# A change to a kernel

A Trainium2 kernel in raw Bass. Each change is traced through the code before it is run; then its result is given, and at the end why.

## The inputs

From the reference program:

~~~python
D_MODEL = 2048
BATCH = 1
SEQ = 128
DEPTH = 1
DEC_BATCH = 1
DEC_SEQ = 128
PAST_LEN = 128
GRID_W = 64
GLA_W = D_MODEL // 2
CONV_W = D_MODEL - GLA_W
GLA_HEADS = 4
DV_HEAD = GLA_W // GLA_HEADS
DK_HEAD = DV_HEAD // 2
GLA_DK = GLA_HEADS * DK_HEAD
GATE_RANK = 16
GATE_TAU = 16.0
CHUNK = 64
CONV_K = 31
N_EXPERTS = 16
N_GROUPS = 4
EXPERTS_PER_GROUP = N_EXPERTS // N_GROUPS
TOP_K = 2
MOE_FF = D_MODEL // 2
EXPERT_BLOCK = 128
DEEPNORM_ALPHA = (2 * DEPTH) ** 0.25
DEEPNORM_BETA = (8 * DEPTH) ** -0.25
EPS = 1e-5
V_START = 2 * GLA_DK
V_END = V_START + GLA_W
SPLIT_POINTS = (GLA_DK, 2 * GLA_DK, V_END, V_END + GLA_W, V_END + GLA_W + GATE_RANK, V_END + GLA_W + 2 * GATE_RANK)
IN_COLS = SPLIT_POINTS[-1] + 2 * CONV_W
kernel_name = 'hybrid_gla_conformer_moe_diffusion_step'
~~~

The reference program's inputs, by name, type and shape:

~~~text
x_prompt: float32 [1, 128, 2048]
x_sample: float32 [1, 128, 2048]
state_gla: float32 [1, 1, 2, 4, 128, 256]
c: float32 [1, 2048]
c_ctx: float32 [2048]
w_mod: float32 [1, 2048, 12288]
b_mod: float32 [1, 12288]
w_in: float32 [1, 2048, 5152]
w_gate_up: float32 [1, 2, 16, 512]
b_gate: float32 [1, 2, 512]
gla_norm_g: float32 [1, 1024]
w_dw: float32 [1, 31, 1024]
b_dw: float32 [1, 1024]
conv_ln_g: float32 [1, 1024]
conv_ln_b: float32 [1, 1024]
w_out: float32 [1, 2048, 2048]
ln1_g: float32 [1, 2048]
ln1_b: float32 [1, 2048]
ln2_g: float32 [1, 2048]
ln2_b: float32 [1, 2048]
w_router: float32 [2048, 16]
b_router: float32 [16]
w_e_gate: float32 [1, 16, 2048, 1024]
w_e_up: float32 [1, 16, 2048, 1024]
w_e_down: float32 [1, 16, 1024, 2048]
~~~

## The kernel

This version passes the check below. Parts that the changes do not touch are left out, as marked.

~~~python
from contextlib import ExitStack
import concourse.bass as bass
from concourse import mybir
ALU = mybir.AluOpType
ACT = mybir.ActivationFunctionType
F32 = mybir.dt.float32
I32 = mybir.dt.int32
U32 = mybir.dt.uint32
AX = mybir.AxisListType
P = 128
G = 2
D = 2048
KT = D // P
BANK = 512
NQ = D // BANK
HEADS, DK, DV = 4, 128, 256
HALF = 64
CAP = 128
ONE, TWO = 32, 64
CONV_W = 1024
CC = CONV_W // P
TAPS, PAD = 31, 15
RANK = 16
NE, NGRP, PER = 16, 4, 4
FF = 1024
FT = FF // P
EPS = 1e-5
ALPHA = 2.0 ** 0.25
TAU = 16.0
QSCALE = DK ** -0.5
SLOTS = 8
UNIT = 2048
SEG_UNITS = KT
PASS_UNITS = 8
PASSES_IN = 5
PASS_COL = (4128, 3104, 0, 1024, 2048)
Z_COL = 3072
GATE_BANKS = {1: (1, 2), 0: (2, 3)}
U_BANKS = (5, 6, 0, 5)
BACK_BANKS = ((6, 0), (1, 6))
H2T_BANKS = (0, 1, 2, 5)
STEP_UNITS = 24
PRE_UNITS = 6 * SEG_UNITS + (PASSES_IN + 2) * PASS_UNITS
MAX_EXTRA = G * P * 2 // (CAP + 1)
NSTEP = NE + MAX_EXTRA
C_ID, C_INCF, C_RESTF, C_INCB, C_RESTB, C_BEFORE, C_ONES, C_IOTA, C_SEL = [P * i for i in range(9)]
C_SUM = C_SEL + 8 * P
C_KEY = C_SUM + 2
C_J = C_KEY + 32
C_EXP = C_J + 16 * MAX_EXTRA
C_OFF = C_EXP + NSTEP + 1
C_END = C_OFF + NSTEP + 1
def hybrid_step(nc, x_prompt, x_sample, state_gla, c, c_ctx, w_mod, b_mod, w_in, w_gate_up, b_gate,
# ... lines 54 to 56 left out
    with ExitStack() as ctx:
        def sb(name, shape, dt=F32):
            return ctx.enter_context(nc.sbuf_tensor(name, shape, dt))
        scratch = nc.dram_tensor("rows_scratch", (3, G, D), F32).ap()
        def sem(name):
            return ctx.enter_context(nc.semaphore(name))
        ps = [ctx.enter_context(nc.psum_tensor(f"bank{i}", [P, BANK], F32)) for i in range(8)]
        ring = sb("ring", [P, SLOTS, UNIT])
        xres = sb("xres", [P, G, D])
        hT = sb("hT", [P, KT, G * P])
        arena = sb("arena", [P, 5 * 2048])
        work = sb("work", [P, 10720])
        const = sb("const", [P, C_END])
        modrow = sb("modrow", [P, 4, BANK])
        lnrow = sb("lnrow", [P, 2, BANK])
        condT = sb("condT", [P, KT, 32])
        gcol = sb("gcol", [P, 3, CC])
        tapT = sb("tapT", [P, CC, 32])
        wr = sb("wr", [P, KT, NE])
        br = sb("br", [P, NE])
        bcol = sb("bcol", [P, 2, NQ, NQ])
        modcol = sb("modcol", [P, 2, NQ, NQ, 2])
        decay = sb("decay", [P, 2, 2, HEADS])
        small = sb("small", [P, 64])
        stats = sb("stats", [P, G, NQ, 6])
# ... lines 82 to 84 left out
        def part(t, at, *dims):
            n = 1
            for d in dims:
                n *= d
            v = t[:, at:at + n]
            if len(dims) == 2:
                return v.rearrange("p (a b) -> p a b", a=dims[0])
            if len(dims) == 3:
                return v.rearrange("p (a b c) -> p a b c", a=dims[0], b=dims[1])
            return v
        qk = part(arena, 0, G, 1024)
        vv = part(arena, 2048, G, 1024)
        rs = part(arena, 4096, G, 1024)
        uu = part(arena, 6144, G, 1024)
# ... lines 99 to 105 left out
        posb = part(arena, 6144, D)
        rows = arena[0:88, 8192:8192 + P]
        h2 = part(arena, 0, G, D)
        acc = part(arena, 4096, G, D)
        g2b = part(arena, 0, G, D)
        g1b = part(arena, 4096, G, D)
        yf = part(arena, 8192, D)
        kTt = part(work, 0, 2, HEADS, P)
# ... lines 114 to 119 left out
        UW = P + 2 * PAD
# ... lines 121 to 126 left out
        XT = part(work, 0, KT, CAP)
        hs = part(work, 2048, 2, BANK)
        hh = part(work, 3072, 2, BANK)
        lng = part(work, 4096, D)
        lnb = part(work, 6144, D)
# ... lines 132 to 138 left out
        wselT = part(work, 10240, G, P)
# ... lines 140 to 142 left out
        before = const[:, C_BEFORE:C_BEFORE + P]
        ones = const[:, C_ONES:C_ONES + P]
        iota = const[:, C_IOTA:C_IOTA + P]
        pick = lambda g, q: const[:, C_SEL + (2 * q + g) * P:C_SEL + (2 * q + g + 1) * P]
        key4 = const[:, C_KEY:C_KEY + 32]
        slot = [sem(f"slot{i}") for i in range(SLOTS)]
        used = sem("weights_used")
        s_zero = sem("zeroed")
        s_const, s_rows, s_tap, s_wz, s_wgu, s_s0, s_wr, s_bmod, s_ln, s_lnb, s_ln2 = [
# ... lines 152 to 160 left out
        seg_out, seg_add, seg_dve = [sem(n) for n in ("seg_out", "seg_added", "seg_evacuated")]
# ... lines 162 to 173 left out
        m_ev, half_out, ln_v, ln_s, xn_rdy, h2_rdy, h2T_ps, h2T_v, h2T_s, lg_ps = [sem(n) for n in (
            "m_evacuated", "out_proj_prompt", "ln1_var", "ln1_sd", "x_normed", "h2_ready", "h2T_ps", "h2T_dve", "h2T_act", "logits_ps")]
        lmax, lexp, sel_rdy, rk_ps, tab_rdy = [sem(n) for n in (
            "logit_max", "logit_exp", "selected", "rank_ps", "steps_ready")]
        dch, ach = sem("dve_chain"), sem("act_chain")
        st_sel, st_gath, st_wTp, st_wN, st_xv, st_cmb, st_add = [sem(n) for n in (
            "step_selected", "step_gather_ps", "step_wT_ps", "step_wT", "step_x", "step_combine_ps", "step_added")]
        bk_a, bk_v, bk_hTp, bk_hT, bk_y = [sem(n) for n in (
            "block_gate", "block_up", "block_hT_ps", "block_hT", "block_y")]
        places_rdy = sem("places_ready")
        x1_rdy, added, g2_ps, g2_ev, t_var, t_sd, t_nrm, t_gain, out_s = [sem(n) for n in (
            "x1_ready", "all_steps_added", "g2_ps", "g2_evacuated", "tail_var", "tail_sd", "tail_normed", "tail_gained", "out_done")]
        t_out = [sem("y_prompt_ready"), sem("y_sample_ready")]
        pch = sem("pool_chain")
        wmod2, win2, wout2 = w_mod[0], w_in[0], w_out[0]
        def pass_bank(p, i):
            return (4 * p + i) % 7
        def pass_end(p):
            return 2 * SEG_UNITS + PASS_UNITS + 2 * PASS_UNITS * p - (1 if p else 0)
        def seg_slice(q):
            return slice(32 * q, 32 * q + 32)
        def for_steps(eng, head, one, two, four):
            eng.wait_ge(tab_rdy, 1)
            with nc.Fori(0, NSTEP, 1, engines=bass.OrderedEngineSet([eng.engine]), head_slot={eng.engine: 0}) as t:
                go = eng.value_load(steps[0:1, 3, bass.ds(t, 1)], min_val=0, max_val=1)
                with eng.If(go > 0):
                    size = eng.value_load(steps[0:1, 1, bass.ds(t, 1)], min_val=1, max_val=3)
                    head(t)
                    with eng.If(size < 2):
                        one(t)
                    with eng.If(size == 2):
                        two(t)
                    with eng.If(size > 2):
                        four(t)
                    eng.wait_ge(tab_rdy, 2)
        block = ctx.enter_context(nc.Block())
        @block.sync
        def _(sp):
            n = 0
            def unit(dst, src):
                nonlocal n
                if n >= SLOTS:
                    sp.wait_ge(used, n - SLOTS + 1)
                sp.dma_start(dst, src).then_inc(slot[n % SLOTS], 16)
                n += 1
            def segment(s, kts=range(KT)):
                for kt in kts:
                    unit(ring[:, n % SLOTS, :], wmod2[kt * P:(kt + 1) * P, s * D:(s + 1) * D])
            def first_mod(qb):
                for s in range(2):
                    for u in range(4):
                        unit(ring[:, n % SLOTS, :].rearrange("p (i n) -> p i n", i=4),
                             wmod2[u * 512:(u + 1) * 512, s * D + qb * BANK:s * D + (qb + 1) * BANK]
                             .rearrange("(i p) n -> p i n", i=4))
            def wide_pass(w, col, us=range(PASS_UNITS), seg=None, kt0=0):
                for i, u in enumerate(us):
                    unit(ring[:, n % SLOTS, :].rearrange("p (i n) -> p i n", i=2),
                         w[u * 256:(u + 1) * 256, col:col + 1024].rearrange("(i p) n -> p i n", i=2))
                    if seg is not None:
                        segment(seg, [kt0 + i])
            first_mod(0)
            for qb in range(1, NQ):
                first_mod(qb)
                wide_pass(win2, PASS_COL[0], (2 * qb - 2, 2 * qb - 1))
            wide_pass(win2, PASS_COL[0], (6, 7))
            for p in range(1, PASSES_IN):
                wide_pass(win2, PASS_COL[p], seg=2 + (p - 1) // 2, kt0=8 * ((p - 1) % 2))
            segment(4)
            wide_pass(wout2, 0)
            wide_pass(wout2, 1024)
            segment(5)
            def expert(t, e):
                for i in range(STEP_UNITS):
                    sl = i % SLOTS
                    r = i // 2
                    if i < 16:
                        w = w_e_gate if i % 2 == 0 else w_e_up
                        src = w[0, e, r * 256:(r + 1) * 256, :].rearrange("(i p) n -> p i n", i=2)
                        dst = ring[:, sl, :].rearrange("p (i n) -> p i n", i=2)
                    else:
                        src = w_e_down[0, e, (i - 16) * P:(i - 15) * P, :]
                        dst = ring[:, sl, :]
                    sp.wait_ge(used, t * STEP_UNITS + (PRE_UNITS + i - SLOTS + 1))
                    sp.dma_start(dst, src).then_inc(slot[sl], 16)
            with sp.Fori(0, PER) as a:
                with sp.Fori(0, NGRP) as b:
                    expert(a * NGRP + b, b * PER + a)
            sp.wait_ge(tab_rdy, 2)
            with sp.Fori(0, MAX_EXTRA) as j:
                go = sp.value_load(steps[0:1, 3, bass.ds(j + NE, 1)], min_val=0, max_val=1)
                eo = sp.value_load(steps[0:1, 0, bass.ds(j + NE, 1)], min_val=0, max_val=NE - 1)
                with sp.If(go > 0):
                    expert(j + NE, eo)
        @block.gpsimd
        def _(pool):
            for t in (condT[:, :, :], modrow[:, :, :], lnrow[:, :, :], wgu, attnT, uT):
                nc.gpsimd.memset(t, 0.0).then_inc(s_zero, 1)
            nc.gpsimd.memset(zT, 1.0).then_inc(s_zero, 1)
            def gates(g):
                for d in range(2):
                    pool.wait_ge(gate_out, 4 * (1 - g) + 2 * d + 2)
                    nc.gpsimd.tensor_tensor(gg[:, g, d, :], gg[:, g, d, :], grelu[:, d, :], ALU.add).then_inc(gate_rdy, 1)
            def add_segment(s):
                pool.wait_ge(seg_out, s - 1)
                nc.gpsimd.tensor_tensor(modrow[:, s - 2, :], modrow[:, s - 2, :], segrow, ALU.add).then_inc(seg_add, 1)
            gates(1)
            pool.wait_ge(s_bmod, 32)
            add_segment(2)
            gates(0)
            add_segment(3)
            pool.wait_ge(ln_v, 2)
            nc.gpsimd.memset(acc, 0.0).then_inc(st_add, 8)
            pool.wait_ge(xn_rdy, 2)
            pool.wait_ge(s_lnb, 32)
            pool.wait_ge(tab_rdy, 2)
            for g in range(G):
                nc.gpsimd.tensor_tensor(xres[:, g, :], xres[:, g, :], lng, ALU.mult).then_inc(pch, 1)
            for g in range(G):
                pool.wait_ge(pch, g + 1)
                nc.gpsimd.tensor_tensor(xres[:, g, :], xres[:, g, :], lnb, ALU.add).then_inc(x1_rdy, 1)
            for g in range(G):
                pool.wait_ge(x1_rdy, g + 1)
                nc.gpsimd.tensor_scalar(xres[:, g, :], xres[:, g, :], ALPHA, None, ALU.mult).then_inc(pch, 1)
            pool.wait_ge(s_ln2, 32)
            pool.wait_ge(t_nrm, 1)
            nc.gpsimd.tensor_tensor(acc[:, 0, :], acc[:, 0, :], lng, ALU.mult).then_inc(t_gain, 1)
            pool.wait_ge(t_gain, 1)
            nc.gpsimd.tensor_tensor(acc[:, 0, :], acc[:, 0, :], lnb, ALU.add).then_inc(t_out[0], 1)
        @block.scalar
        def _(act):
            n = 0
            def link(ins):
                nonlocal n
                n += 1
                ins.then_inc(ach, 1)
                act.wait_ge(ach, n)
# ... lines 310 to 353 left out
            def gates(g, banks):
                if g == 0:
                    act.wait_ge(gate_rdy, 2)
                for d in range(2):
                    dst = gg[:, g, d, :]
                    act.wait_ge(gate_ps, 2 * (1 - g) + d + 1)
                    nc.scalar.activation(grelu[:, d, :], ps[banks[d]][:, :], ACT.Relu, scale=-1.0).then_inc(gate_out, 1)
                    link(nc.scalar.activation(dst, ps[banks[d]][:, :], ACT.Abs))
                    link(nc.scalar.activation(dst, dst, ACT.Exp, scale=-1.0))
                    nc.scalar.activation(dst, dst, ACT.Ln, bias=ones[:, 0:1]).then_inc(gate_out, 1)
# ... lines 364 to 379 left out
            def keep(place, signal):
                for g in range(G):
                    act.dma_start(scratch[place, g].rearrange("(q j) -> q j", q=NQ),
                                  modrow[g:97 + g:32, place, :]).then_inc(signal, 16)
            def broadcast(dst, place, signal):
                for g in range(G):
                    act.dma_start(dst[:, g, :], scratch[place, g].partition_broadcast(P)).then_inc(signal, 16)
# ... lines 387 to 444 left out
            for g in range(G):
                nc.scalar.activation(rt[:, 1, g * NE:(g + 1) * NE], rt[:, 0, g * NE:(g + 1) * NE], ACT.Exp,
                                     bias=small[:, 44 + g:45 + g], accum_out=small[:, 48 + g:49 + g]).then_inc(lexp, 1)
            def head(t):
                pass
            def up_done(t):
                act.wait_ge(used, t * STEP_UNITS + (PRE_UNITS + 16))
            def down_done(t):
                act.wait_ge(used, t * STEP_UNITS + (PRE_UNITS + 24))
            def one(t):
                up_done(t)
                nc.scalar.copy(hs[:, 0, :], ps[0][:, :]).then_inc(bk_a, 1)
                act.wait_ge(bk_hTp, t * 2 + 1)
                nc.scalar.activation(hs[:, 1, 0:256], ps[4][:, 0:256], ACT.Silu).then_inc(bk_a, 1)
                down_done(t)
                nc.scalar.copy(yf[:, 0:BANK], ps[6][:, :]).then_inc(bk_y, 4)
            def two(t):
                up_done(t)
                nc.scalar.activation(hs[:, 0, :], ps[0][:, :], ACT.Silu).then_inc(bk_a, 2)
                down_done(t)
                nc.scalar.copy(yf[:, 0:BANK], ps[5][:, :]).then_inc(bk_y, 2)
            def four(t):
                up_done(t)
                for hf in range(2):
                    nc.scalar.activation(hs[:, hf, :], ps[hf][:, :], ACT.Silu).then_inc(bk_a, 1)
                down_done(t)
                for q in range(2):
                    nc.scalar.copy(yf[:, q * BANK:(q + 1) * BANK], ps[4 + q][:, :]).then_inc(bk_y, 1)
            for_steps(act, head, one, two, four)
            act.wait_ge(x1_rdy, 2)
            act.dma_start(lng, ln2_g[0].partition_broadcast(P)).then_inc(s_ln2, 16)
            act.dma_start(lnb, ln2_b[0].partition_broadcast(P)).then_inc(s_ln2, 16)
            for j in range(G * NQ):
                g, q = divmod(j, NQ)
                act.wait_ge(g2_ps, j + 1)
                nc.scalar.copy(g2b[:, g, q * BANK:(q + 1) * BANK], ps[j][:, :]).then_inc(g2_ev, 1)
            for g in range(G):
                act.wait_ge(t_var, g + 1)
                nc.scalar.activation(small[:, 40 + g:41 + g], small[:, 37 + 2 * g:38 + 2 * g], ACT.Sqrt,
                                     bias=small[:, 63:64]).then_inc(t_sd, 1)
            act.wait_ge(t_out[0], 1)
            act.dma_start(y_prompt[0], acc[:, 0, :]).then_inc(out_s, 16)
            for i in range(2):
                cs = slice(i * D // 2, (i + 1) * D // 2)
                act.wait_ge(t_out[1], i + 1)
                act.dma_start(y_sample[0, :, cs], acc[:, 1, cs]).then_inc(out_s, 16)
            act.wait_ge(out_s, 48)
        @block.tensor
        def _(pe):
            n = 0
            mm = nc.tensor.matmul
            tr = nc.tensor.transpose
            def arrive():
                pe.wait_ge(slot[n % SLOTS], 16 * (n // SLOTS + 1))
# ... lines 499 to 506 left out
            def seg_units(bank, kts):
                nonlocal n
                for kt in kts:
                    arrive()
                    for q in range(NQ):
                        last = mm(ps[bank][seg_slice(q), :], condT[:, kt, :],
                                  ring[:, n % SLOTS, q * BANK:(q + 1) * BANK], start=(kt == 0), stop=(kt == KT - 1))
                    last.then_inc(used, 1)
                    n += 1
# ... lines 516 to 537 left out
            def wide_pass(bank, us=range(PASS_UNITS), before=None, after=None):
                nonlocal n
                for u in us:
                    arrive()
                    for i in range(2):
                        kt = 2 * u + i
                        for k in range(4):
                            if before and kt == 0:
                                before(k)
                            g, hf = divmod(k, 2)
                            last = mm(ps[bank[k]][:, :], hT[:, kt, g * P:(g + 1) * P],
                                      ring[:, n % SLOTS, i * 1024 + hf * BANK:i * 1024 + (hf + 1) * BANK],
                                      start=(kt == 0), stop=(kt == KT - 1))
                    last.then_inc(used, 1)
                    n += 1
                    if after:
                        after(u)
# ... lines 555 to 584 left out
            def gates(g, banks):
                for d in range(2):
                    mm(ps[banks[d]][:, :], zT[:, g * P:(g + 1) * P], wgu[:, d, :], start=True, stop=True).then_inc(gate_ps, 1)
# ... lines 588 to 641 left out
            def segment_part(k):
                seg_units(0, range((0, 3, 6, 9, 12)[k], (3, 6, 9, 12, 16)[k]))
# ... lines 644 to 741 left out
            def logits(g):
                if g == 0:
                    pe.wait_ge(s_wr, 32)
                pe.wait_ge(h2T_v, 2 * (g + 1))
                pe.wait_ge(h2T_s, 2 * (g + 1))
                for kt in range(KT):
                    last = mm(ps[4][:, g * NE:(g + 1) * NE], hT[:, kt, g * P:(g + 1) * P], wr[:, kt, :],
                              start=(kt == 0), stop=(kt == KT - 1))
                last.then_inc(lg_ps, 1)
# ... lines 751 to 771 left out
            seg_units(3, range(8, 10))
            logits(1)
            seg_units(3, range(10, 11))
            seg_units(3, range(11, 16))
            pe.wait_ge(sel_rdy, 1)
            s_g = [rt[:, 8, 0:NE], rt[:, 8, NE:2 * NE]]
            mm(ps[5][:, 0:NE], before, s_g[0], start=True, stop=True)
            mm(ps[5][:, NE:2 * NE], before, s_g[1], start=True, stop=False)
            mm(ps[5][:, NE:2 * NE], ones, s_g[0], start=False, stop=True)
            mm(ps[5][:, 32:48], ones, s_g[0], start=True, stop=False)
            last = mm(ps[5][:, 32:48], ones, s_g[1], start=False, stop=True)
            last.then_inc(rk_ps, 1)
            def unit_in(t, i):
                pe.wait_ge(slot[i % SLOTS], t * 48 + 16 * (PRE_UNITS // SLOTS + i // SLOTS + 1))
            def head(t):
                pe.wait_ge(st_sel, t + 1)
                for kt in range(KT):
                    if kt % 4 == 0:
                        pe.wait_ge(st_add, t * 8 + (kt // 4 + 1))
                    for g in range(G):
                        last = mm(ps[kt // 4][:, (kt % 4) * P:(kt % 4 + 1) * P],
                                  h2[:, g, kt * P:(kt + 1) * P], sel[:, g, :], start=(g == 0), stop=(g == 1))
                    if kt % 4 == 3:
                        last.then_inc(st_gath, 1)
                pe.wait_ge(st_add, t * 8 + 8)
                for g in range(G):
                    last = tr(ps[4][:, g * P:(g + 1) * P], wsel[:, g, :], ident)
                last.then_inc(st_wTp, 1)
                pe.wait_ge(st_xv, t * 4 + 4)
            def up(t, rows, place):
                for i in range(16):
                    unit_in(t, i)
                    for k in range(2):
                        kt = 2 * (i // 2) + k
                        for hf in range(2):
                            bank, at, chains = place(i % 2, k, hf)
                            last = mm(ps[bank][at:at + rows, :], XT[:, kt, 0:rows],
                                      ring[:, i % SLOTS, k * 1024 + hf * BANK:k * 1024 + (hf + 1) * BANK],
                                      start=(i < 2 and k < chains), stop=(i >= 14 and k >= 2 - chains))
                    last.then_inc(used, 1)
            def down(t, rows, weights, place):
                pe.wait_ge(bk_hT, t * 2 + 2)
                for i in range(FT):
                    unit_in(t, 16 + i)
                    for q in range(NQ):
                        bank, at = place(q)
                        last = mm(ps[bank][at:at + rows, :], weights(i), ring[:, (16 + i) % SLOTS, q * BANK:(q + 1) * BANK],
                                  start=(i == 0), stop=(i == FT - 1))
                    last.then_inc(used, 1)
                pe.wait_ge(bk_y, t * 4 + 4)
            def one(t):
                up(t, ONE, lambda s, k, hf: (s, 64 * k + 32 * hf, 2))
                pe.wait_ge(st_wN, t + 1)
                pe.wait_ge(bk_a, t * 2 + 1)
                for c in range(4):
                    last = mm(ps[4][:, c * 64:(c + 1) * 64], hs[:, 0, c * P:(c + 1) * P], fold, start=True, stop=True)
                last.then_inc(bk_hTp, 1)
                pe.wait_ge(bk_v, t * 2 + 2)
                for c in range(4):
                    last = mm(ps[5][:, c * 64:(c + 1) * 64], hh[:, 0, c * P:(c + 1) * P], fold, start=True, stop=True)
                last.then_inc(bk_hTp, 1)
                down(t, ONE, lambda i: hTs[:, i % 4, ONE * (i // 4):ONE * (i // 4 + 1)], lambda q: (6, ONE * q))
                for j in range(G * NQ):
                    g, q = divmod(j, NQ)
                    r = slice(ONE * q, ONE * q + ONE)
                    mm(ps[j][:, :], wselT[r, g, :], yf[r, 0:BANK], start=True, stop=True).then_inc(st_cmb, 1)
            def two(t):
                up(t, TWO, lambda s, k, hf: (s, 64 * hf, 1))
                pe.wait_ge(st_wN, t + 1)
                pe.wait_ge(bk_v, t * 2 + 2)
                for c in range(4):
                    last = tr(ps[4][:, c * P:(c + 1) * P], hh[:, 0, c * P:(c + 1) * P], ident)
                last.then_inc(bk_hTp, 2)
                down(t, TWO, lambda i: hT8[:, i % 4, TWO * (i // 4):TWO * (i // 4 + 1)], lambda q: (5 + q // 2, TWO * (q % 2)))
                for j in range(G * NQ):
                    g, q = divmod(j, NQ)
                    r = slice(TWO * (q % 2), TWO * (q % 2) + TWO)
                    mm(ps[j][:, :], wselT[r, g, :], yf[r, (q // 2) * BANK:(q // 2 + 1) * BANK],
                       start=True, stop=True).then_inc(st_cmb, 1)
            def four(t):
                up(t, P, lambda s, k, hf: (2 * s + hf, 0, 1))
                pe.wait_ge(st_wN, t + 1)
                for hf in range(2):
                    pe.wait_ge(bk_v, t * 2 + hf + 1)
                    for c in range(4):
                        last = tr(ps[4 + hf][:, c * P:(c + 1) * P], hh[:, hf, c * P:(c + 1) * P], ident)
                    last.then_inc(bk_hTp, 1)
                down(t, P, lambda i: hT8[:, i, :], lambda q: (4 + q, 0))
                for j in range(G * NQ):
                    g, q = divmod(j, NQ)
                    mm(ps[j][:, :], wselT[:, g, :], yf[:, q * BANK:(q + 1) * BANK], start=True, stop=True).then_inc(st_cmb, 1)
            pe.wait_ge(seg_dve, 2)
            pe.wait_ge(places_rdy, 1)
            for_steps(pe, head, one, two, four)
            pe.wait_ge(added, 1)
            for j in range(G * NQ):
                g, q = divmod(j, NQ)
                mm(ps[j][:, :], pick(g, q), modrow[:, 3, :], start=True, stop=True).then_inc(g2_ps, 1)
        @block.vector
        def _(dve):
            n = 0
            v = nc.vector
            def link(ins):
                nonlocal n
                n += 1
                ins.then_inc(dch, 1)
                dve.wait_ge(dch, n)
# ... lines 879 to 998 left out
            def segment_in(s, bank, units):
                dve.wait_ge(used, units)
                v.tensor_tensor(modrow[:, s - 2, :], ps[bank][:, :], modrow[:, s - 2, :], ALU.add).then_inc(seg_dve, 1)
# ... lines 1002 to 1097 left out
            link(v.tensor_reduce(small[:, 24:26], g16(5), AX.X, ALU.add))
            link(v.reciprocal(small[:, 26:28], small[:, 24:26]))
            link(v.tensor_tensor(g16(5), g16(5), bN(small[:, 26:28]), ALU.mult))
            segment_in(5, 3, PRE_UNITS)
            dve.wait_ge(rk_ps, 1)
            link(v.scalar_tensor_tensor(f(7), ps[5][:, 0:32], 1.0, f(8), ALU.add, ALU.mult))
            link(v.tensor_scalar(f(7), f(7), -1.0, None, ALU.add))
# ... lines 1105 to 1123 left out
            def extra_steps():
                link(v.tensor_scalar(ov, cnt, CAP + 0.5, None, ALU.is_gt))
                link(v.tensor_copy(rt[:, 11, 0:NE], ov))
                cum = rt[:, prefix(11, 12, NE), 0:NE]
                link(v.tensor_tensor(ex(0), jn(cum), jrow, ALU.is_le))
                link(v.tensor_reduce(exs(1), ex(0), AX.X, ALU.add))
                link(v.tensor_scalar(steps[:, 0, NE:NSTEP], exs(1), NE - 1.0, None, ALU.min))
                v.tensor_scalar(steps[:, 3, NE:NSTEP], exs(1), NE - 0.5, None, ALU.is_lt).then_inc(tab_rdy, 1)
# ... lines 1132 to 1138 left out
            def select_next(t):
                e = dve.value_load(steps[0:1, 0, bass.ds(t, 1)], min_val=0, max_val=NE - 1)
                at = dve.value_load(steps[0:1, 2, bass.ds(t, 1)], min_val=0, max_val=3 * P)
                select(t, e, places[:, bass.ds(at, P)])
            def head(t):
                for i in range(4):
                    dve.wait_ge(st_gath, t * 4 + (i + 1))
                    v.tensor_copy(XT[:, 4 * i:4 * i + 4, :],
                                  ps[i][:, :].rearrange("p (k s) -> p k s", k=4)).then_inc(st_xv, 1)
                dve.wait_ge(st_wTp, t + 1)
                v.tensor_copy(wselT, ps[4][:, 0:256].rearrange("p (g t) -> p g t", g=G)).then_inc(st_wN, 1)
                select_next(t + 1)
            def add(t):
                for j in range(8):
                    g, q = divmod(j, 4)
                    cs = slice(q * BANK, (q + 1) * BANK)
                    dve.wait_ge(st_cmb, t * 8 + (j + 1))
                    v.tensor_tensor(acc[:, g, cs], ps[j][:, :], acc[:, g, cs], ALU.add).then_inc(st_add, 1)
            def one(t):
                dve.wait_ge(used, t * STEP_UNITS + (PRE_UNITS + 16))
                v.tensor_copy(hh[:, 0, :], ps[1][:, :]).then_inc(bk_v, 2)
                dve.wait_ge(bk_hTp, t * 2 + 2)
                dve.wait_ge(bk_a, t * 2 + 2)
                v.tensor_tensor(hTs, hs[:, 1, 0:256].rearrange("p (c s) -> p c s", c=4),
                                ps[5][:, 0:256].rearrange("p (c s) -> p c s", c=4), ALU.mult).then_inc(bk_hT, 2)
                add(t)
            def two(t):
                dve.wait_ge(bk_a, t * 2 + 2)
                v.tensor_tensor(hh[:, 0, :], hs[:, 0, :], ps[1][:, :], ALU.mult).then_inc(bk_v, 2)
                dve.wait_ge(bk_hTp, t * 2 + 2)
                v.tensor_copy(hT8[:, 0:4, :], ps[4][:, :].rearrange("p (c s) -> p c s", c=4)).then_inc(bk_hT, 2)
                dve.wait_ge(used, t * STEP_UNITS + (PRE_UNITS + 24))
                v.tensor_copy(yf[:, BANK:2 * BANK], ps[6][:, :]).then_inc(bk_y, 2)
                add(t)
            def four(t):
                for hf in range(2):
                    dve.wait_ge(bk_a, t * 2 + hf + 1)
                    v.tensor_tensor(hh[:, hf, :], hs[:, hf, :], ps[2 + hf][:, :], ALU.mult).then_inc(bk_v, 1)
                for hf in range(2):
                    dve.wait_ge(bk_hTp, t * 2 + hf + 1)
                    v.tensor_copy(hT8[:, 4 * hf:4 * hf + 4, :],
                                  ps[4 + hf][:, :].rearrange("p (c s) -> p c s", c=4)).then_inc(bk_hT, 1)
                dve.wait_ge(used, t * STEP_UNITS + (PRE_UNITS + 24))
                for q in range(2, 4):
                    v.tensor_copy(yf[:, q * BANK:(q + 1) * BANK], ps[4 + q][:, :]).then_inc(bk_y, 1)
                add(t)
            dve.wait_ge(places_rdy, 1)
            dve.wait_ge(tab_rdy, 1)
            select_next(0)
            extra_steps()
            for_steps(dve, head, one, two, four)
            v.memset(small[:, 62:63], 0.0).then_inc(added, 1)
            dve.wait_ge(pch, 2 * G)
            for g in range(G):
                for q in range(NQ):
                    j = NQ * g + q
                    cs = slice(q * BANK, (q + 1) * BANK)
                    dve.wait_ge(g2_ev, j + 1)
                    link(v.tensor_tensor(acc[:, g, cs], acc[:, g, cs], g2b[:, g, cs], ALU.mult))
                    link(v.tensor_tensor(acc[:, g, cs], acc[:, g, cs], xres[:, g, cs], ALU.add))
                    link(v.bn_stats(stats[:, g, q, :], acc[:, g, cs]))
                v.bn_aggr(small[:, 36 + 2 * g:38 + 2 * g], stats[:, g, :, :]).then_inc(t_var, 1)
                if g == 0:
                    dve.wait_ge(t_sd, 1)
                    link(v.reciprocal(small[:, 42:43], small[:, 40:41]))
                    v.tensor_scalar(acc[:, 0, :], acc[:, 0, :], small[:, 36:37], small[:, 42:43],
                                    ALU.subtract, ALU.mult).then_inc(t_nrm, 1)
            dve.wait_ge(s_ln2, 32)
            dve.wait_ge(t_sd, 2)
            link(v.reciprocal(small[:, 43:44], small[:, 41:42]))
            for i in range(2):
                cs = slice(i * D // 2, (i + 1) * D // 2)
                link(v.scalar_tensor_tensor(acc[:, 1, cs], acc[:, 1, cs], small[:, 38:39], lng[:, cs], ALU.subtract, ALU.mult))
                v.scalar_tensor_tensor(acc[:, 1, cs], acc[:, 1, cs], small[:, 43:44], lnb[:, cs],
                                       ALU.mult, ALU.add).then_inc(t_out[1], 1)
_INS = ['x_prompt', 'x_sample', 'state_gla', 'c', 'c_ctx', 'w_mod', 'b_mod', 'w_in', 'w_gate_up', 'b_gate',
        'gla_norm_g', 'w_dw', 'b_dw', 'conv_ln_g', 'conv_ln_b', 'w_out', 'ln1_g', 'ln1_b', 'ln2_g', 'ln2_b',
        'w_router', 'b_router', 'w_e_gate', 'w_e_up', 'w_e_down']
_OUTS = [((1, 128, 2048), 'float32'), ((1, 128, 2048), 'float32'), ((1, 1, 2, 4, 128, 256), 'float32')]
def _constants():
# ... lines 1219 to 1234 left out
    t[:, C_KEY:C_KEY + 32] = np.tile([4, 3, 2, 1], 8)
# ... lines 1236 to 1246 left out
def kernel(**inputs):
# ... lines 1248 to 1254 left out
    for name, a in [(n, inputs[n]) for n in _INS] + [("table", table), ("pos", pos)]:
        a = _np.ascontiguousarray(a)
        arrays[f"in_{name}_dram"] = a
        args.append(nc.dram_tensor(f"in_{name}_dram", a.shape, _mybir.dt.from_np(a.dtype), kind="ExternalInput").ap())
    for i, (shape, dtype) in enumerate(_OUTS):
        dt = _mybir.dt.from_np(_np.dtype(dtype))
        args.append(nc.dram_tensor(f"out_{i}_dram", shape, dt, kind="ExternalOutput").ap())
# ... lines 1262 to 1265 left out
~~~

## The check

Each version is built for the chip and then run in the instruction-level simulator with its race detector on. The run must end, and the outputs must be finite and agree with the reference within bounds. A version can fail by a data race, a semaphore race, a deadlock, NaN or inf, wrong values, a read of memory that it has not written, or a refusal by the build. The simulator fills memory that was never written with NaN and refuses most reads of bytes that still belong to an earlier tile. The race detector takes semaphore waits and drains, with what follows from them, as order. Queue order serves between TensorE's matmuls and transposes, except in the row-tile case below; on another engine it does not order a compute instruction's write after an earlier compute instruction's read, whatever the distance. It also counts as data races, when nothing orders them, two engines on one PSUM bank and 32-partition quadrant, reads included; two matmuls from different row tiles of one tiling mode into one bank and quadrant; and two Pool instructions in which different Q7 cores both read or both write the same 16 partitions, the cores being counted from each operand's start partition. A wait on an engine's compute instruction covers its earlier compute instructions. Most reads of SBUF or PSUM bytes last written under another tensor's name are refused, padding included.

## Change 1, to the kernel above

~~~diff
--- before.py
+++ after.py
@@ -29,6 +29,7 @@
 TAU = 16.0
 QSCALE = DK ** -0.5
 SLOTS = 8
+DEEP = 12
 UNIT = 2048
 SEG_UNITS = KT
 PASS_UNITS = 8
@@ -57,7 +58,7 @@
     with ExitStack() as ctx:
         def sb(name, shape, dt=F32):
             return ctx.enter_context(nc.sbuf_tensor(name, shape, dt))
-        scratch = nc.dram_tensor("rows_scratch", (3, G, D), F32).ap()
+        scratch = nc.dram_tensor("rows_scratch", (4, G, D), F32).ap()
         def sem(name):
             return ctx.enter_context(nc.semaphore(name))
         ps = [ctx.enter_context(nc.psum_tensor(f"bank{i}", [P, BANK], F32)) for i in range(8)]
@@ -67,12 +68,8 @@
         arena = sb("arena", [P, 5 * 2048])
         work = sb("work", [P, 10720])
         const = sb("const", [P, C_END])
-        modrow = sb("modrow", [P, 4, BANK])
-        lnrow = sb("lnrow", [P, 2, BANK])
-        condT = sb("condT", [P, KT, 32])
+        late = sb("late", [P, 2 * UNIT])
         gcol = sb("gcol", [P, 3, CC])
-        tapT = sb("tapT", [P, CC, 32])
-        wr = sb("wr", [P, KT, NE])
         br = sb("br", [P, NE])
         bcol = sb("bcol", [P, 2, NQ, NQ])
         modcol = sb("modcol", [P, 2, NQ, NQ, 2])
@@ -92,6 +89,11 @@
             if len(dims) == 3:
                 return v.rearrange("p (a b c) -> p a b c", a=dims[0], b=dims[1])
             return v
+        modrow = part(late, 0, 4, BANK)
+        lnrow = part(late, UNIT, 2, BANK)
+        condT = part(late, UNIT + 1024, KT, 32)
+        tapT = part(late, UNIT + 1536, CC, 32)
+        wr = part(late, UNIT + 1792, KT, NE)
         qk = part(arena, 0, G, 1024)
         vv = part(arena, 2048, G, 1024)
         rs = part(arena, 4096, G, 1024)
@@ -106,8 +108,7 @@
         posb = part(arena, 6144, D)
         rows = arena[0:88, 8192:8192 + P]
         h2 = part(arena, 0, G, D)
-        acc = part(arena, 4096, G, D)
-        g2b = part(arena, 0, G, D)
+        g2b = part(arena, 4096, G, D)
         g1b = part(arena, 4096, G, D)
         yf = part(arena, 8192, D)
         kTt = part(work, 0, 2, HEADS, P)
@@ -143,9 +144,15 @@
         before = const[:, C_BEFORE:C_BEFORE + P]
         ones = const[:, C_ONES:C_ONES + P]
         iota = const[:, C_IOTA:C_IOTA + P]
-        pick = lambda g, q: const[:, C_SEL + (2 * q + g) * P:C_SEL + (2 * q + g + 1) * P]
+        g2q = const[:, C_SEL:C_SEL + G * BANK].rearrange("p (g n) -> p g n", g=G)
         key4 = const[:, C_KEY:C_KEY + 32]
-        slot = [sem(f"slot{i}") for i in range(SLOTS)]
+        def buffer(sl):
+            if sl < SLOTS:
+                return ring[:, sl, :]
+            if sl < SLOTS + 2:
+                return hT[:, KT // 2 * (sl - SLOTS):KT // 2 * (sl - SLOTS + 1), :].rearrange("p k t -> p (k t)")
+            return late[:, UNIT * (sl - SLOTS - 2):UNIT * (sl - SLOTS - 1)]
+        slot = [sem(f"slot{i}") for i in range(DEEP)]
         used = sem("weights_used")
         s_zero = sem("zeroed")
         s_const, s_rows, s_tap, s_wz, s_wgu, s_s0, s_wr, s_bmod, s_ln, s_lnb, s_ln2 = [
@@ -180,9 +187,9 @@
             "step_selected", "step_gather_ps", "step_wT_ps", "step_wT", "step_x", "step_combine_ps", "step_added")]
         bk_a, bk_v, bk_hTp, bk_hT, bk_y = [sem(n) for n in (
             "block_gate", "block_up", "block_hT_ps", "block_hT", "block_y")]
-        places_rdy = sem("places_ready")
-        x1_rdy, added, g2_ps, g2_ev, t_var, t_sd, t_nrm, t_gain, out_s = [sem(n) for n in (
-            "x1_ready", "all_steps_added", "g2_ps", "g2_evacuated", "tail_var", "tail_sd", "tail_normed", "tail_gained", "out_done")]
+        places_rdy, g2_row, g2_in = [sem(n) for n in ("places_ready", "g2_rows_kept", "g2_broadcast")]
+        x1_rdy, t_var, t_sd, out_s = [sem(n) for n in (
+            "x1_ready", "tail_var", "tail_sd", "out_done")]
         t_out = [sem("y_prompt_ready"), sem("y_sample_ready")]
         pch = sem("pool_chain")
         wmod2, win2, wout2 = w_mod[0], w_in[0], w_out[0]
@@ -242,22 +249,28 @@
             wide_pass(wout2, 0)
             wide_pass(wout2, 1024)
             segment(5)
-            def expert(t, e):
+            def expert(t, e, first=False):
                 for i in range(STEP_UNITS):
-                    sl = i % SLOTS
+                    sl = i % DEEP
                     r = i // 2
                     if i < 16:
                         w = w_e_gate if i % 2 == 0 else w_e_up
                         src = w[0, e, r * 256:(r + 1) * 256, :].rearrange("(i p) n -> p i n", i=2)
-                        dst = ring[:, sl, :].rearrange("p (i n) -> p i n", i=2)
+                        dst = buffer(sl).rearrange("p (i n) -> p i n", i=2)
                     else:
                         src = w_e_down[0, e, (i - 16) * P:(i - 15) * P, :]
-                        dst = ring[:, sl, :]
-                    sp.wait_ge(used, t * STEP_UNITS + (PRE_UNITS + i - SLOTS + 1))
+                        dst = buffer(sl)
+                    if first and i < SLOTS:
+                        sp.wait_ge(used, PRE_UNITS + i - SLOTS + 1)
+                    elif first and i == SLOTS:
+                        sp.wait_ge(lg_ps, 2)
+                    elif first and i == SLOTS + 2:
+                        sp.wait_ge(g2_row, 32)
+                    elif not first or i >= DEEP:
+                        sp.wait_ge(used, t * STEP_UNITS + (PRE_UNITS + i - DEEP + 1))
                     sp.dma_start(dst, src).then_inc(slot[sl], 16)
-            with sp.Fori(0, PER) as a:
-                with sp.Fori(0, NGRP) as b:
-                    expert(a * NGRP + b, b * PER + a)
+            for t in range(NE):
+                expert(t, t % NGRP * PER + t // NGRP, t == 0)
             sp.wait_ge(tab_rdy, 2)
             with sp.Fori(0, MAX_EXTRA) as j:
                 go = sp.value_load(steps[0:1, 3, bass.ds(j + NE, 1)], min_val=0, max_val=1)
@@ -281,8 +294,6 @@
             add_segment(2)
             gates(0)
             add_segment(3)
-            pool.wait_ge(ln_v, 2)
-            nc.gpsimd.memset(acc, 0.0).then_inc(st_add, 8)
             pool.wait_ge(xn_rdy, 2)
             pool.wait_ge(s_lnb, 32)
             pool.wait_ge(tab_rdy, 2)
@@ -294,11 +305,6 @@
             for g in range(G):
                 pool.wait_ge(x1_rdy, g + 1)
                 nc.gpsimd.tensor_scalar(xres[:, g, :], xres[:, g, :], ALPHA, None, ALU.mult).then_inc(pch, 1)
-            pool.wait_ge(s_ln2, 32)
-            pool.wait_ge(t_nrm, 1)
-            nc.gpsimd.tensor_tensor(acc[:, 0, :], acc[:, 0, :], lng, ALU.mult).then_inc(t_gain, 1)
-            pool.wait_ge(t_gain, 1)
-            nc.gpsimd.tensor_tensor(acc[:, 0, :], acc[:, 0, :], lnb, ALU.add).then_inc(t_out[0], 1)
         @block.scalar
         def _(act):
             n = 0
@@ -445,6 +451,17 @@
             for g in range(G):
                 nc.scalar.activation(rt[:, 1, g * NE:(g + 1) * NE], rt[:, 0, g * NE:(g + 1) * NE], ACT.Exp,
                                      bias=small[:, 44 + g:45 + g], accum_out=small[:, 48 + g:49 + g]).then_inc(lexp, 1)
+            act.wait_ge(seg_dve, 2)
+            keep(3, g2_row)
+            act.wait_ge(g2_row, 32)
+            broadcast(g2b, 3, g2_in)
+            for g in range(G):
+                for q in range(NQ):
+                    act.dma_start(g2q[32 * q:32 * q + 32, g, :],
+                                  scratch[3, g, q * BANK:(q + 1) * BANK].partition_broadcast(32)).then_inc(g2_in, 16)
+            act.wait_ge(x1_rdy, 2)
+            act.dma_start(lng, ln2_g[0].partition_broadcast(P)).then_inc(s_ln2, 16)
+            act.dma_start(lnb, ln2_b[0].partition_broadcast(P)).then_inc(s_ln2, 16)
             def head(t):
                 pass
             def up_done(t):
@@ -456,8 +473,6 @@
                 nc.scalar.copy(hs[:, 0, :], ps[0][:, :]).then_inc(bk_a, 1)
                 act.wait_ge(bk_hTp, t * 2 + 1)
                 nc.scalar.activation(hs[:, 1, 0:256], ps[4][:, 0:256], ACT.Silu).then_inc(bk_a, 1)
-                down_done(t)
-                nc.scalar.copy(yf[:, 0:BANK], ps[6][:, :]).then_inc(bk_y, 4)
             def two(t):
                 up_done(t)
                 nc.scalar.activation(hs[:, 0, :], ps[0][:, :], ACT.Silu).then_inc(bk_a, 2)
@@ -471,24 +486,17 @@
                 for q in range(2):
                     nc.scalar.copy(yf[:, q * BANK:(q + 1) * BANK], ps[4 + q][:, :]).then_inc(bk_y, 1)
             for_steps(act, head, one, two, four)
-            act.wait_ge(x1_rdy, 2)
-            act.dma_start(lng, ln2_g[0].partition_broadcast(P)).then_inc(s_ln2, 16)
-            act.dma_start(lnb, ln2_b[0].partition_broadcast(P)).then_inc(s_ln2, 16)
-            for j in range(G * NQ):
-                g, q = divmod(j, NQ)
-                act.wait_ge(g2_ps, j + 1)
-                nc.scalar.copy(g2b[:, g, q * BANK:(q + 1) * BANK], ps[j][:, :]).then_inc(g2_ev, 1)
             for g in range(G):
                 act.wait_ge(t_var, g + 1)
                 nc.scalar.activation(small[:, 40 + g:41 + g], small[:, 37 + 2 * g:38 + 2 * g], ACT.Sqrt,
                                      bias=small[:, 63:64]).then_inc(t_sd, 1)
-            act.wait_ge(t_out[0], 1)
-            act.dma_start(y_prompt[0], acc[:, 0, :]).then_inc(out_s, 16)
-            for i in range(2):
-                cs = slice(i * D // 2, (i + 1) * D // 2)
-                act.wait_ge(t_out[1], i + 1)
-                act.dma_start(y_sample[0, :, cs], acc[:, 1, cs]).then_inc(out_s, 16)
-            act.wait_ge(out_s, 48)
+            y_out = (y_prompt, y_sample)
+            for i in range(4):
+                g, hf = divmod(i, 2)
+                cs = slice(hf * D // 2, (hf + 1) * D // 2)
+                act.wait_ge(t_out[g], hf + 1)
+                act.dma_start(y_out[g][0, :, cs], xres[:, g, cs]).then_inc(out_s, 16)
+            act.wait_ge(out_s, 64)
         @block.tensor
         def _(pe):
             n = 0
@@ -772,7 +780,6 @@
             seg_units(3, range(8, 10))
             logits(1)
             seg_units(3, range(10, 11))
-            seg_units(3, range(11, 16))
             pe.wait_ge(sel_rdy, 1)
             s_g = [rt[:, 8, 0:NE], rt[:, 8, NE:2 * NE]]
             mm(ps[5][:, 0:NE], before, s_g[0], start=True, stop=True)
@@ -781,8 +788,10 @@
             mm(ps[5][:, 32:48], ones, s_g[0], start=True, stop=False)
             last = mm(ps[5][:, 32:48], ones, s_g[1], start=False, stop=True)
             last.then_inc(rk_ps, 1)
+            seg_units(3, range(11, 16))
             def unit_in(t, i):
-                pe.wait_ge(slot[i % SLOTS], t * 48 + 16 * (PRE_UNITS // SLOTS + i // SLOTS + 1))
+                sl = i % DEEP
+                pe.wait_ge(slot[sl], t * 32 + 16 * ((PRE_UNITS // SLOTS if sl < SLOTS else 0) + i // DEEP + 1))
             def head(t):
                 pe.wait_ge(st_sel, t + 1)
                 for kt in range(KT):
@@ -806,7 +815,7 @@
                         for hf in range(2):
                             bank, at, chains = place(i % 2, k, hf)
                             last = mm(ps[bank][at:at + rows, :], XT[:, kt, 0:rows],
-                                      ring[:, i % SLOTS, k * 1024 + hf * BANK:k * 1024 + (hf + 1) * BANK],
+                                      buffer(i % DEEP)[:, k * 1024 + hf * BANK:k * 1024 + (hf + 1) * BANK],
                                       start=(i < 2 and k < chains), stop=(i >= 14 and k >= 2 - chains))
                     last.then_inc(used, 1)
             def down(t, rows, weights, place):
@@ -815,10 +824,9 @@
                     unit_in(t, 16 + i)
                     for q in range(NQ):
                         bank, at = place(q)
-                        last = mm(ps[bank][at:at + rows, :], weights(i), ring[:, (16 + i) % SLOTS, q * BANK:(q + 1) * BANK],
+                        last = mm(ps[bank][at:at + rows, :], weights(i), buffer((16 + i) % DEEP)[:, q * BANK:(q + 1) * BANK],
                                   start=(i == 0), stop=(i == FT - 1))
                     last.then_inc(used, 1)
-                pe.wait_ge(bk_y, t * 4 + 4)
             def one(t):
                 up(t, ONE, lambda s, k, hf: (s, 64 * k + 32 * hf, 2))
                 pe.wait_ge(st_wN, t + 1)
@@ -834,7 +842,9 @@
                 for j in range(G * NQ):
                     g, q = divmod(j, NQ)
                     r = slice(ONE * q, ONE * q + ONE)
-                    mm(ps[j][:, :], wselT[r, g, :], yf[r, 0:BANK], start=True, stop=True).then_inc(st_cmb, 1)
+                    if q == 0:
+                        pe.wait_ge(bk_y, t * 4 + 2 * (g + 1))
+                    mm(ps[j][:, :], wselT[r, g, :], yf[r, g * BANK:(g + 1) * BANK], start=True, stop=True).then_inc(st_cmb, 1)
             def two(t):
                 up(t, TWO, lambda s, k, hf: (s, 64 * hf, 1))
                 pe.wait_ge(st_wN, t + 1)
@@ -843,6 +853,7 @@
                     last = tr(ps[4][:, c * P:(c + 1) * P], hh[:, 0, c * P:(c + 1) * P], ident)
                 last.then_inc(bk_hTp, 2)
                 down(t, TWO, lambda i: hT8[:, i % 4, TWO * (i // 4):TWO * (i // 4 + 1)], lambda q: (5 + q // 2, TWO * (q % 2)))
+                pe.wait_ge(bk_y, t * 4 + 4)
                 for j in range(G * NQ):
                     g, q = divmod(j, NQ)
                     r = slice(TWO * (q % 2), TWO * (q % 2) + TWO)
@@ -857,16 +868,13 @@
                         last = tr(ps[4 + hf][:, c * P:(c + 1) * P], hh[:, hf, c * P:(c + 1) * P], ident)
                     last.then_inc(bk_hTp, 1)
                 down(t, P, lambda i: hT8[:, i, :], lambda q: (4 + q, 0))
+                pe.wait_ge(bk_y, t * 4 + 4)
                 for j in range(G * NQ):
                     g, q = divmod(j, NQ)
                     mm(ps[j][:, :], wselT[:, g, :], yf[:, q * BANK:(q + 1) * BANK], start=True, stop=True).then_inc(st_cmb, 1)
             pe.wait_ge(seg_dve, 2)
             pe.wait_ge(places_rdy, 1)
             for_steps(pe, head, one, two, four)
-            pe.wait_ge(added, 1)
-            for j in range(G * NQ):
-                g, q = divmod(j, NQ)
-                mm(ps[j][:, :], pick(g, q), modrow[:, 3, :], start=True, stop=True).then_inc(g2_ps, 1)
         @block.vector
         def _(dve):
             n = 0
@@ -1098,7 +1106,6 @@
             link(v.tensor_reduce(small[:, 24:26], g16(5), AX.X, ALU.add))
             link(v.reciprocal(small[:, 26:28], small[:, 24:26]))
             link(v.tensor_tensor(g16(5), g16(5), bN(small[:, 26:28]), ALU.mult))
-            segment_in(5, 3, PRE_UNITS)
             dve.wait_ge(rk_ps, 1)
             link(v.scalar_tensor_tensor(f(7), ps[5][:, 0:32], 1.0, f(8), ALU.add, ALU.mult))
             link(v.tensor_scalar(f(7), f(7), -1.0, None, ALU.add))
@@ -1153,7 +1160,22 @@
                     g, q = divmod(j, 4)
                     cs = slice(q * BANK, (q + 1) * BANK)
                     dve.wait_ge(st_cmb, t * 8 + (j + 1))
-                    v.tensor_tensor(acc[:, g, cs], ps[j][:, :], acc[:, g, cs], ALU.add).then_inc(st_add, 1)
+                    v.tensor_tensor(xres[:, g, cs], ps[j][:, :], xres[:, g, cs], ALU.add).then_inc(st_add, 1)
+            gained = [hs[:, 0, :], hs[:, 1, :], hh[:, 0, :], hh[:, 1, :]]
+            def gain_add(t):
+                dve.wait_ge(pch, 2 * G)
+                dve.wait_ge(g2_in, 16 * (G + G * NQ))
+                for j in range(9):
+                    if j < 8:
+                        g, q = divmod(j, 4)
+                        dve.wait_ge(st_cmb, t * 8 + (j + 1))
+                        v.tensor_tensor(gained[j % 4], ps[j][:, :], g2b[:, g, q * BANK:(q + 1) * BANK],
+                                        ALU.mult).then_inc(st_add, 1)
+                    if j:
+                        g, q = divmod(j - 1, 4)
+                        cs = slice(q * BANK, (q + 1) * BANK)
+                        dve.wait_ge(st_add, t * 8 + (8 + j))
+                        v.tensor_tensor(xres[:, g, cs], gained[(j - 1) % 4], xres[:, g, cs], ALU.add)
             def one(t):
                 dve.wait_ge(used, t * STEP_UNITS + (PRE_UNITS + 16))
                 v.tensor_copy(hh[:, 0, :], ps[1][:, :]).then_inc(bk_v, 2)
@@ -1161,6 +1183,11 @@
                 dve.wait_ge(bk_a, t * 2 + 2)
                 v.tensor_tensor(hTs, hs[:, 1, 0:256].rearrange("p (c s) -> p c s", c=4),
                                 ps[5][:, 0:256].rearrange("p (c s) -> p c s", c=4), ALU.mult).then_inc(bk_hT, 2)
+                dve.wait_ge(g2_in, 16 * (G + G * NQ))
+                dve.wait_ge(used, t * STEP_UNITS + (PRE_UNITS + 24))
+                for g in range(G):
+                    v.tensor_tensor(yf[:, g * BANK:(g + 1) * BANK], ps[6][:, :], g2q[:, g, :], ALU.mult).then_inc(bk_y, 2)
+                dve.wait_ge(pch, 2 * G)
                 add(t)
             def two(t):
                 dve.wait_ge(bk_a, t * 2 + 2)
@@ -1169,7 +1196,7 @@
                 v.tensor_copy(hT8[:, 0:4, :], ps[4][:, :].rearrange("p (c s) -> p c s", c=4)).then_inc(bk_hT, 2)
                 dve.wait_ge(used, t * STEP_UNITS + (PRE_UNITS + 24))
                 v.tensor_copy(yf[:, BANK:2 * BANK], ps[6][:, :]).then_inc(bk_y, 2)
-                add(t)
+                gain_add(t)
             def four(t):
                 for hf in range(2):
                     dve.wait_ge(bk_a, t * 2 + hf + 1)
@@ -1181,36 +1208,28 @@
                 dve.wait_ge(used, t * STEP_UNITS + (PRE_UNITS + 24))
                 for q in range(2, 4):
                     v.tensor_copy(yf[:, q * BANK:(q + 1) * BANK], ps[4 + q][:, :]).then_inc(bk_y, 1)
-                add(t)
+                gain_add(t)
             dve.wait_ge(places_rdy, 1)
             dve.wait_ge(tab_rdy, 1)
             select_next(0)
+            segment_in(5, 3, PRE_UNITS)
+            v.memset(small[:, 62:63], 0.0).then_inc(st_add, 8)
             extra_steps()
             for_steps(dve, head, one, two, four)
-            v.memset(small[:, 62:63], 0.0).then_inc(added, 1)
-            dve.wait_ge(pch, 2 * G)
             for g in range(G):
                 for q in range(NQ):
-                    j = NQ * g + q
-                    cs = slice(q * BANK, (q + 1) * BANK)
-                    dve.wait_ge(g2_ev, j + 1)
-                    link(v.tensor_tensor(acc[:, g, cs], acc[:, g, cs], g2b[:, g, cs], ALU.mult))
-                    link(v.tensor_tensor(acc[:, g, cs], acc[:, g, cs], xres[:, g, cs], ALU.add))
-                    link(v.bn_stats(stats[:, g, q, :], acc[:, g, cs]))
+                    link(v.bn_stats(stats[:, g, q, :], xres[:, g, q * BANK:(q + 1) * BANK]))
                 v.bn_aggr(small[:, 36 + 2 * g:38 + 2 * g], stats[:, g, :, :]).then_inc(t_var, 1)
-                if g == 0:
-                    dve.wait_ge(t_sd, 1)
-                    link(v.reciprocal(small[:, 42:43], small[:, 40:41]))
-                    v.tensor_scalar(acc[:, 0, :], acc[:, 0, :], small[:, 36:37], small[:, 42:43],
-                                    ALU.subtract, ALU.mult).then_inc(t_nrm, 1)
             dve.wait_ge(s_ln2, 32)
-            dve.wait_ge(t_sd, 2)
-            link(v.reciprocal(small[:, 43:44], small[:, 41:42]))
-            for i in range(2):
-                cs = slice(i * D // 2, (i + 1) * D // 2)
-                link(v.scalar_tensor_tensor(acc[:, 1, cs], acc[:, 1, cs], small[:, 38:39], lng[:, cs], ALU.subtract, ALU.mult))
-                v.scalar_tensor_tensor(acc[:, 1, cs], acc[:, 1, cs], small[:, 43:44], lnb[:, cs],
-                                       ALU.mult, ALU.add).then_inc(t_out[1], 1)
+            for g in range(G):
+                dve.wait_ge(t_sd, g + 1)
+                link(v.reciprocal(small[:, 42 + g:43 + g], small[:, 40 + g:41 + g]))
+                for hf in range(2):
+                    cs = slice(hf * D // 2, (hf + 1) * D // 2)
+                    link(v.scalar_tensor_tensor(xres[:, g, cs], xres[:, g, cs], small[:, 36 + 2 * g:37 + 2 * g], lng[:, cs],
+                                                ALU.subtract, ALU.mult))
+                    v.scalar_tensor_tensor(xres[:, g, cs], xres[:, g, cs], small[:, 42 + g:43 + g], lnb[:, cs],
+                                           ALU.mult, ALU.add).then_inc(t_out[g], 1)
 _INS = ['x_prompt', 'x_sample', 'state_gla', 'c', 'c_ctx', 'w_mod', 'b_mod', 'w_in', 'w_gate_up', 'b_gate',
         'gla_norm_g', 'w_dw', 'b_dw', 'conv_ln_g', 'conv_ln_b', 'w_out', 'ln1_g', 'ln1_b', 'ln2_g', 'ln2_b',
         'w_router', 'b_router', 'w_e_gate', 'w_e_up', 'w_e_down']
~~~

### Trace

1. The diff in order.
- `DEEP = 12`; `scratch` gets 4 places.
- `modrow`, `lnrow`, `condT`, `tapT`, `wr` become views of `late` (4096 columns).
- `acc` goes. `g2b` moves to arena 4096..8191, and `g2q` replaces `pick` at `C_SEL`.
- `buffer(sl)` adds two units in `hT` and two in `late`, with 12 slot semaphores.
- `g2_row` and `g2_in` are new; `added`, `g2_ps`, `g2_ev`, `t_nrm`, `t_gain` go.
- Sync: twelve-deep expert loads, the first 16 experts unrolled.
- Pool: the `acc` memset and the prompt tail go.
- Scalar: g2 goes through DRAM, `lng`/`lnb` load before the steps, the `yf` copy in `one` goes, and there are four output DMAs.
- Tensor: five segment units follow the rank, new slot counts, moved `bk_y` waits, no final g2 matmuls.
- Vector: `segment_in(5)` moves, steps accumulate into `xres`, `gain_add` is new, the tail is rewritten.

2. Space and names. The five views use 2048 + 1024 + 512 + 256 + 256 = 4096 columns, which is `2 * UNIT`, so SBUF does not grow. `hT` holds 16 × 256 = 4096 columns, two units of 2048. `g2q` needs 2 × 512 = 1024 columns and `C_SEL` owns 8 × 128 = 1024. Every view stays under its own tensor's name.

3. Do slot counts agree? `PRE_UNITS` = 96 + 56 = 152, and 152 / 8 = 19 fills of each old slot. Step 0, i = 0 waits for 16 × 20 on slot 0. At i = 8 the slot is new and the wait is 16; at i = 12 slot 0 needs 16 × 21. Each step fills every slot twice, hence `t * 32`. Step 15, i = 23 waits on slot 11 for 480 + 32 = 512, its 32nd fill. The counts match.

4. Are old bytes free? At t = 0, i = 0 the wait is `used` >= 145, after unit 144, slot 0's last pre-unit. At i = 7 it is 152. At i = 12 it is 153, after expert unit 0. At t = 1, i = 0 it is 152 + 24 - 11 = 165, after unit 12 of step 0, which last used slot 0. Slots 8 and 9 overwrite `hT` behind `sp.wait_ge(lg_ps, 2)`, and `lg_ps` sits on the last matmul of each `logits`. Slots 10 and 11 follow `g2_row` >= 32, reached only after both `keep` DMAs read `modrow`. That chain starts at `used` >= 152, after the last `condT` matmul, which also follows the `wr` matmuls. The late loads are ordered.

5. Could the new waits form a cycle? Scalar waits `seg_dve` 2 after `lexp`. Vector reaches `segment_in(5, 3, PRE_UNITS)` after `places_rdy`, `tab_rdy` 1 and `select_next(0)`. TensorE issues the last five segment units after the rank without waiting on any of these. The places code is partly left out; no printed later line on Sync, Pool, Scalar or TensorE raises `places_rdy`. The Pool chain to `pch` 4 needs `tab_rdy` 2, raised by `extra_steps` before any step adds. No cycle is visible.

6. Is the g2 broadcast complete? `keep(3, g2_row)` issues two DMAs, count 32. `broadcast` adds two and the loop eight: 10 × 16 = 160 = `16 * (G + G * NQ)`. Both semaphores are awaited only at full totals, as the Trainium skill's DMA page requires. `g2q[32 * q:32 * q + 32, g, :]` holds quarter q, matching the `ps[6]` rows that `down` wrote at `ONE * q`. The destination `g2b` previously held `g1b`; its consumer precedes the router chain leading to `seg_dve`.

7. Arithmetic. Old: (sum of steps) × g2 + ALPHA × x1. New: `xres` already holds ALPHA × x1 at `pch` 4, and each contribution is scaled before its add. In `one` the scale is applied to `yf` per g, and the matmul reads `yf[r, g * BANK:(g + 1) * BANK]`. In the larger forms `g2b[:, g, ...]` scales the result. These are the same sums.

8. `gain_add` by hand, t = 0. `st_add` starts at 8 from the memset. j = 0 multiplies into `gained[0]`, giving 9. j = 1 multiplies into `gained[1]`, then waits 9 and adds from `gained[0]`. At j = 4 the multiply rewrites `gained[0]`, read by the add in trip 1; trip 3 waited 11, the multiply of trip 2, issued after that add. At j = 8 the wait is 16 and only the add runs. Both the read after write and the reuse are closed.

9. Who overwrites `gained` next? The last reads of `hs` halves are in trips 5 and 6, before the multiply of trip 7, which gives the count of 16 that TensorE's next head awaits. Scalar's next write follows that through `used`. The `hh` halves are rewritten only after Vector's next `st_xv`, TensorE's up pass and `used` or `bk_a`. The last add into `xres` is likewise covered before the next step's adds.

10. Banks in `one`. Vector reads `ps[6]` for g = 1 while TensorE combines g = 0 into banks 0 to 3. Banks 4 to 7 follow `bk_y` 4. TensorE's next head rewrites bank i after `st_add` passed its reader. The combine keeps each row tile in its own bank. `bk_y` at t × 4 + 2 can be met only by Vector's increment in that form. No bank conflict follows.

11. The first `bn_stats`. The removed `added` and `g2_ev` chain waited for the final adds. The new tail reads `xres[:, 0, 0:512]` first. If the last executed step is `two` or `four`, its trip-8 wait covers add 0, and the first `link` covers the others before their reads. If it is `one`, `add(t)` waits only on `st_cmb`, so add 0 has seven later adds and no Vector completion wait before the read. The remaining question is a distant read after write on one in-order engine. The Trainium skill's VectorE page measures staleness between consecutive operations and says one intervening Vector operation removes it. The check's distance-free wording concerns a write after a read. That leaves a possible race, dependent on routing and on how the detector treats this distance.

12. Tail. Each `bn_stats` is linked, `bn_aggr` raises `t_var`, and `t_sd` returns before `small` is read. The gain pass is linked before the bias pass. `lng` and `lnb` are loaded after `x1_rdy` 2 and awaited by `s_ln2` 32. Four output DMAs give 64.

13. Forecast. The count changes, buffer reuse and g2 path all close. The riskiest new access is the first tail read of `xres` after a `one` step. Seven intervening adds stand behind its producer, but no semaphore does, so a data race is the main alternative to a pass. A pass is somewhat more likely.

Verdict before the run: it passes the check (chance of passing: 60 in 100).

### Result

The version failed with a data race.

~~~text
RaceCondition: Single-core race (core 0)
READ(xres) without proper synchronization with prior op WRITE(xres) which is DVE instruction #841, but this READ is only synchronized with DVE instructions through #840.
Prior Instruction I-4835 : DVE TensorTensor wait:S[step_combine_ps]>=R[DVE_tmp_4832] out=[dt.float32@xres_set:[[4096, 128], [1, 512]]] in=[dt.float32@bank0_set:[[512, 128], [1, 512]], dt.float32@xres_set:[[4096, 128], [1, 512]]] op=AluOpType.add  update:S[step_added]++1
Current Instruction I-5050 : DVE BNStats out=[dt.float32@stats_set:[[48, 128], [1, 6]]] in=[dt.float32@xres_set:[[4096, 128], [1, 512]]]  update:S[dve_chain]++1
~~~

## Trying a fix

Step 11 found this fault. The prior operation, DVE #841 (I-4835), is `add(t)`'s bank-0 add in `one`; I-5050 is the first tail `bn_stats`, synchronized only through #840. One linked Vector instruction after `for_steps` covers every earlier add, whatever the executed step count.

~~~diff
--- before.py
+++ after.py
@@ -1217,4 +1217,5 @@
             extra_steps()
             for_steps(dve, head, one, two, four)
+            link(v.memset(small[:, 62:63], 0.0))
             for g in range(G):
                 for q in range(NQ):
~~~

The wait on `dch` after the `memset` covers all earlier Vector instructions, so `bn_stats` reads `xres` after every add, from `one` or `gain_add`. The count stays right because `link` raises and awaits the same `n`, outside the loop. The earlier write of `small[:, 62:63]` precedes the linked operations of `extra_steps`. A fault in the tail, not yet reached, is the remaining risk; its later reads and writes are linked or awaited, so a pass is likely. Chance of passing: 90 in 100.

The patched version passed the check.

The run confirms that the linked `memset` gives the first `bn_stats` its missing order; the patched version was not run on a chip. The patch cures the fault and keeps the whole change. `dve.wait_ge(st_add, t * 8 + 16)` after `add(t)` in `one` would also close it, in every such step.

## Why change 1 failed

The deciding rule is the check's: among compute instructions, queue order serves only between TensorE's matmuls and transposes, except in the row-tile case. Before the change, Vector raised `added` after the loop and its tail waited on `g2_ev`, two engines later. The Trainium skill's VectorE page measures stale same-engine reads with no semaphore, but says one intervening Vector operation removes them. Seven adds intervene here, so by that measurement no stale read is expected on the chip, though the page adds that AWS's compiler takes a same-engine read after a write to need a semaphore.

The trace in hindsight. Step 11 found the exact pair, then discounted it: "The check's distance-free wording concerns a write after a read. That leaves a possible race". The check accepts semaphore waits and drains as order, and among compute instructions grants queue order only "between TensorE's matmuls and transposes", except in the row-tile case. A Vector read after a Vector write thus needs a wait or a drain at any distance; the missing sentence about distance gave no exemption. The skill page's intervening operation speaks of the chip, not of the detector.



Step 13 then set the seven intervening adds against the missing semaphore and forecast a pass. The recounts in steps 3, 4, 6 and 8 hold, and the patched version's run showed no second fault.

To carry over. When a change removes a cross-engine round trip between writes and a later read on one engine other than TensorE, find the semaphore wait or drain that now covers the last writes. For this checker intervening instructions of that engine do not count, even where, as here on Vector, the skill page's measurement leads one to expect no stale read on the chip.
